# A change to a kernel

A Trainium2 kernel in raw Bass. Each change is traced through the code before it is run; then its result is given, and at the end why.

## The inputs

From the reference program:

~~~python
D_MODEL = 1024
BATCH = 1
SEQ = 512
DEPTH = 2
DEC_BATCH = 8
DEC_SEQ = 8
PAST_LEN = 4096
PAGE_SIZE = 128
N_MIXERS = 2
N_A_LAYERS = (DEPTH + 1) // 2
N_B_LAYERS = DEPTH // 2
CHUNK = 128
A_HEADS = 4
A_WIDTH = 3 * D_MODEL
A_HEAD_DIM = A_WIDTH // A_HEADS
CONV_WIDTH = 3
B_WIDTH = D_MODEL
N_GROUPS = 4
EXPERTS_PER_GROUP = 4
N_EXPERTS = N_GROUPS * EXPERTS_PER_GROUP
TOP_K_INNER = 2
D_EXPERT = D_MODEL // 4
PLE_DIM = 256
LN_EPS = 1e-5
DEEPNORM_ALPHA = (2 * DEPTH) ** 0.25
DEEPNORM_BETA = (8 * DEPTH) ** -0.25
kernel_name = "hybrid_chunkgmlp_shortconv_hmoe_step"
_drawn_inputs = setup_inputs
def setup_inputs(seed: int = 0) -> dict:
    key = jax.random.key(seed)
    ks = jax.random.split(key, 32)
    f32 = jnp.float32
    def nrm(k, shape, scale):
        return jax.random.normal(k, shape, f32) * scale
    return {
        "x_prompt": nrm(ks[0], (BATCH, SEQ, D_MODEL), 1.0),
        "x_sample": nrm(ks[1], (DEC_BATCH, DEC_SEQ, D_MODEL), 1.0),
        "state_conv": nrm(ks[2], (N_B_LAYERS, DEC_BATCH, CONV_WIDTH - 1, B_WIDTH), 1.0),
        "p_prompt": nrm(ks[3], (DEPTH, BATCH, SEQ, PLE_DIM), 1.0),
        "p_sample": nrm(ks[4], (DEPTH, DEC_BATCH, DEC_SEQ, PLE_DIM), 1.0),
        "a_w_in": nrm(ks[5], (N_A_LAYERS, D_MODEL, 2 * A_WIDTH), D_MODEL ** -0.5),
        "a_b_in": nrm(ks[6], (N_A_LAYERS, 2 * A_WIDTH), 0.02),
        "a_ln_g": 1.0 + nrm(ks[7], (N_A_LAYERS, A_WIDTH), 0.05),
        "a_ln_b": nrm(ks[8], (N_A_LAYERS, A_WIDTH), 0.02),
        "a_w_s": nrm(ks[9], (N_A_LAYERS, A_HEADS, CHUNK, CHUNK), 0.5 * CHUNK ** -0.5),
        "a_b_s": 1.0 + nrm(ks[10], (N_A_LAYERS, A_HEADS, CHUNK), 0.1),
        "a_w_out": nrm(ks[11], (N_A_LAYERS, A_WIDTH, D_MODEL), DEEPNORM_BETA * A_WIDTH ** -0.5),
        "b_w_in": nrm(ks[12], (N_B_LAYERS, D_MODEL, 3 * B_WIDTH), D_MODEL ** -0.5),
        "b_conv_w": nrm(ks[13], (N_B_LAYERS, CONV_WIDTH, B_WIDTH), CONV_WIDTH ** -0.5),
        "b_w_out": nrm(ks[14], (N_B_LAYERS, B_WIDTH, D_MODEL), DEEPNORM_BETA * B_WIDTH ** -0.5),
        "ln1_g": 1.0 + nrm(ks[15], (DEPTH, D_MODEL), 0.05),
        "ln1_b": nrm(ks[16], (DEPTH, D_MODEL), 0.02),
        "ln2_g": 1.0 + nrm(ks[17], (DEPTH, D_MODEL), 0.05),
        "ln2_b": nrm(ks[18], (DEPTH, D_MODEL), 0.02),
        "moe_w_group": nrm(ks[19], (DEPTH, D_MODEL, N_GROUPS), D_MODEL ** -0.5),
        "moe_b_group": nrm(ks[20], (DEPTH, N_GROUPS), 0.01),
        "moe_w_expert": nrm(ks[21], (DEPTH, D_MODEL, N_EXPERTS), D_MODEL ** -0.5),
        "moe_b_expert": nrm(ks[22], (DEPTH, N_EXPERTS), 0.01),
        "moe_w_gate_up": nrm(ks[23], (DEPTH, N_EXPERTS, D_MODEL, 2 * D_EXPERT), D_MODEL ** -0.5),
        "moe_w_down": nrm(ks[24], (DEPTH, N_EXPERTS, D_EXPERT, D_MODEL), DEEPNORM_BETA * D_EXPERT ** -0.5),
        "ple_w_gate": nrm(ks[25], (DEPTH, D_MODEL, D_MODEL), D_MODEL ** -0.5),
        "ple_b_gate": nrm(ks[26], (DEPTH, D_MODEL), 0.02),
        "ple_w_proj": nrm(ks[27], (DEPTH, PLE_DIM, D_MODEL), DEEPNORM_BETA * PLE_DIM ** -0.5),
    }
def setup_inputs(seed=0):
    import zlib
    import numpy as np
    out = dict(_drawn_inputs(seed))
    spreads = {}
    factors = {'a_ln_b': 2.884, 'moe_b_group': 24.546, 'moe_b_expert': 20.254, 'ple_b_gate': 8.0}
    for name, (base, spread) in spreads.items():
        noise = np.random.default_rng([zlib.crc32(name.encode()), seed]).standard_normal(out[name].shape)
        drawn = base * np.exp(spread * noise) if base else spread * noise
        out[name] = __import__('jax').numpy.asarray(drawn.astype(out[name].dtype))
    for name, factor in factors.items():
        out[name] = (out[name] * factor).astype(out[name].dtype)
    return out
~~~

## The kernel

This version passes the check below. Parts that the changes do not touch are left out, as marked.

~~~python
import concourse.bass as bass
from concourse import mybir
from contextlib import ExitStack
P = 128
D = 1024
KT = D // P
TP, TS = 512, 64
T = TP + TS
NT = 5
HALF = T // 2
AW = 3072
NH = 4
NE = 16
F = 256
# ... lines 15 to 19 left out
UNIT = 2048
# ... lines 21 to 31 left out
U_E = [U_P[0] + 4, 0]
EU = 3 * NE
U_G = [U_E[0] + EU, 0]
# ... lines 35 to 38 left out
U_G[1] = U_E[1] + EU
# ... lines 40 to 56 left out
        self.eng, self.sem, self.base, self.k, self.it, self.per = eng, sem, 0, 0, 0, 0
    def enter(self, it, per):
        self.base, self.it, self.per, self.k = self.base + self.k, it, per, 0
    def leave(self, n):
        assert self.k == self.per, (self.k, self.per)
        self.base, self.k, self.it, self.per = self.base + self.per * n, 0, 0, 0
# ... lines 63 to 66 left out
def trunk(nc, x_in, outs):
# ... lines 68 to 86 left out
    def at(name, shape, dt, off):
        return nc.alloc_sbuf_tensor_at(name, shape, dt, offset=off)
# ... lines 89 to 98 left out
    whi = new("w_hi", [P, 4, UNIT], f32r)
    wlo = new("w_lo", [P, 4, UNIT], f32r)
# ... lines 101 to 109 left out
    iota = new("iota", [P, P])
# ... lines 111 to 113 left out
    earlier = new("earlier_or_equal", [P, 4, 4])
# ... lines 115 to 134 left out
    w_slot = new("slot_weight", [P, 4])
# ... lines 136 to 138 left out
    S0 = top[0]
# ... lines 140 to 164 left out
    wr = at("w_router", [P, KT, 20], f32, S0 + 43520)
    wrp = at("w_router_hi_lo", [P, KT, RW], f32r, S0 + 44160)
    br = at("b_router", [P, 20], f32, S0 + 46208)
    lgT = at("logits_turned", [RW, 3 * P], f32, S0 + 46304)
    o_sb = at("y_rows", [P, NT, D], f32, S0 + 23040)
    def xh(name, shape, dt, off):
        n = 4
        for s in shape[1:]:
            n *= s
        assert XH0 + off + n <= XH1, name
        return at(name, shape, dt, XH0 + off)
    lnp = xh("ln_params", [P, 2, D], f32, 0)
    p_tok = xh("p_tok", [P, NT, PLE], f32, 8192)
    pThi = xh("pT_hi", [P, 2, T], f32r, 13312)
    pTlo = xh("pT_lo", [P, 2, T], f32r, 17920)
    hTh = [xh("x1T_hi0", [P, KT, P], f32r, 22528), xh("x1T_hi1", [P, KT, P], f32r, 8192)]
    hTl = [xh("x1T_lo0", [P, KT, P], f32r, 26624), xh("x1T_lo1", [P, KT, P], f32r, 30720)]
    xoff = [0]
    def xt(name, shape, dt=f32):
# ... lines 184 to 189 left out
        return at(name, shape, dt, S0 + 18432 + off)
    moff = [4 * UNIT]
    def mid(name, shape, dt=f32):
# ... lines 193 to 198 left out
        return at(name, shape, dt, XT0 + off)
    toff = [34816]
    def tail(name, shape, dt=f32):
# ... lines 202 to 207 left out
        return at(name, shape, dt, XH0 + off)
    koff = [2 * 4 * UNIT]
    def kept(name, shape, dt=f32):
# ... lines 211 to 216 left out
        return at(name, shape, dt, XT0 + off)
    raw_more = at("w_raw_more", [P, 2, UNIT], f32, XT0)
# ... lines 219 to 223 left out
    last_at = kept("last_places", [P, 4, 2])
# ... lines 225 to 246 left out
    xg = xh("x_gathered", [P, 2, D], f32, 0)
    zero = at("zero_rows", [P, D], f32, S0 + 18432)
    eTh = xh("xgT_hi", [P, D], f32r, 8192)
    eTl = xh("xgT_lo", [P, D], f32r, 28672)
    act_a = xh("expert_act", [P, 2, F], f32, 16384)
    aTh = xh("expert_actT_hi", [P, F], f32r, 18432)
    aTl = xh("expert_actT_lo", [P, F], f32r, 19456)
# ... lines 254 to 260 stand in the diff
            return xg[0:n, :, :]
        return (raw_more[0:n, 1, :] if i == 0 else raw[0:n, (2, 1, 3)[i - 2], :]).rearrange("p (k d) -> p k d", k=2)
    def yrows(i, n, k):
        return yrows_of(i, n)[:, k, :]
    ctx = ExitStack()
    with ctx:
        ps = ctx.enter_context(nc.psum_tensor("ps", [P, 8, 512], f32))
        def sem(name):
            return ctx.enter_context(nc.semaphore(name))
# ... lines 270 to 278 left out
        eu_used = sem("expert_unit_used")
# ... lines 280 to 303 left out
        n2_turn, n2_scaled, xp_hi, xp_lo = sem("rows_turned_n2"), sem("x2_scaled"), sem("x_part_hi_ready"), sem("x_part_lo_ready")
        xtp, eth_ok, etl_ok = sem("xg_turned"), sem("xgT_hi_ready"), sem("xgT_lo_ready")
        si_ok, a_ok, at_ok, ath_ok, atl_ok = sem("silu_done"), sem("a_ready"), sem("a_turned"), sem("aT_hi_ready"), sem("aT_lo_ready")
# ... lines 307 to 313 stand in the diff
        past_t, last_ok, last_t, last_cp, cs_st = sem("past_turned"), sem("last_ready"), sem("last_turned"), sem("last_copied"), sem("conv_state_stored")
        out_t, out_a, out_d, out_st = sem("out_turned"), sem("out_copied_act"), sem("out_copied_dve"), sem("rows_stored")
        dch, pch = sem("vector_chain"), sem("pool_chain")
# ... lines 317 to 324 left out
        def w4(w, j, k, c0, n=P):
            return w[:, (j + turn_of[0]) % 4, k * 512 + c0:k * 512 + c0 + n]
# ... lines 327 to 362 left out
        def raw_slot(d):
            for l in range(DEPTH):
# ... lines 365 to 367 left out
                if 0 <= e < EU:
                    return (1, 2, 3, 4, 0)[e] if e < 5 else (1, 2, 3, 5, 4, 0)[(e - 5) % 6]
                if EU <= e < EU + 4:
                    return (2, 3, 0, 1)[e - EU]
# ... lines 372 to 386 left out
        def loads_of_slot(d, it=0, step=0):
            per = 6 if any(U_E[l] <= d < U_G[l] for l in range(DEPTH)) else 4
# ... lines 389 to 392 left out
        def dn_unit(s):
            return 3 * s + 4 if s < NE - 1 else EU - 1
        def tiles_through(d):
# ... lines 396 to 401 left out
            for u0, m0 in ((U_G[1], M_G[1] + KT), (U_P[1], M_P[1]), (U_CH, M_CH), (U_G[0], M_G[0] + KT), (U_P[0], M_P[0])):
                if d >= u0:
                    return m0 + 2 * (d - u0 + 1)
        def wait_used(eng, d, it=0, step=0):
            for l in range(DEPTH):
# ... lines 407 to 410 left out
                if U_E[l] + 4 <= d < U_G[l] + 4:
                    eng.wait_ge(eu_used, it * step + (EU * l + d - U_E[l] - 3))
# ... lines 413 to 420 left out
        LAST_BANK = (4, 6)
        def down_bank(s):
            return 4 if s < NE - 1 else 2
# ... lines 424 to 433 left out
        def _(sp):
# ... lines 435 to 466 left out
            for l in range(DEPTH):
# ... lines 468 to 484 left out
                def load_step(s, it=None):
# ... lines 486 to 489 left out
                    if s:
                        expert_load(dn_unit(s - 1), d_src[at_ - 1, :, :].rearrange("(p k) c -> p k c", p=P), D, it)
# ... lines 492 to 497 left out
                    load_step(s)
                def gate_load(j):
# ... lines 500 to 507 stand in the diff
                    sp.wait_ge(split_done, U_E[l] + EU)
                    sp.wait_ge(ov[l]["idxcopied"], 1)
# ... lines 510 to 523 left out
                    sp.dma_start(yrows_of(i, tok(i)), y_rows[P * i:P * i + tok(i)]).then_inc(yg_ld[i], 16)
                for par in range(2):
                    sp.wait_ge(y_st[par], 16 * (NE // 2 * (l + 1) - 1))
# ... lines 527 to 532 stand in the diff
                for par in range(2):
                    sp.wait_ge(y_st[par], 16 * (NE // 2) * (l + 1))
                sp.wait_ge(split_done, U_G[l] + 1)
                rows_load(2)
                rows_load(3)
                sp.wait_ge(split_done, U_G[l] + 2)
                rows_load(4)
                sp.wait_ge(zq_ok, NT * l + 4)
                gate_load(3)
                if l == 0:
                    sp.wait_ge(zq_ok, NT)
                if l == 0:
                    sp.wait_ge(split_done, U_CH)
                    with sp.Fori(0, 2) as it:
                        for j in range(4):
                            load_unit(0, j, cols8(bw_in, it * 512 + (D * (1 + j % 2) + 256 * (j // 2))), shape=256,
# ... lines 549 to 554 left out
            for u, (i, h) in enumerate(OUT_UNITS):
# ... lines 556 to 563 left out
        def _(pool):
# ... lines 565 to 582 left out
            pool.iota(iota[:, :], pattern=[[1, P]], base=0, channel_multiplier=0, allow_small_or_imprecise_dtypes=True)
# ... lines 584 to 587 left out
            pool.iota(thresholds[:, :], pattern=[[CAP, 4]], base=CAP, channel_multiplier=0, allow_small_or_imprecise_dtypes=True)
            pool.iota(ovf_base[:, :], pattern=[[-P, NE]], base=NE * CAP - CAP, channel_multiplier=0, allow_small_or_imprecise_dtypes=True)
            pool.iota(iota_e[:, :], pattern=[[P, NE]], base=0, channel_multiplier=0, allow_small_or_imprecise_dtypes=True)
            ch.link(pool.iota(rowval[:, :, :], pattern=[[-T, 2], [-P, NT]], base=2 * T, channel_multiplier=-1, allow_small_or_imprecise_dtypes=True))
# ... lines 592 to 609 left out
            def vparams(r, out=gb):
                for n, name in enumerate(("a_ln_g", "a_ln_b")):
# ... lines 612 to 649 left out
            for l in range(DEPTH):
                pool.wait_ge(mt_done, M_P[l] - KT)
                for n, g in enumerate((x_in["ln1_g"], x_in["ln1_b"])):
                    pool.dma_start(lnp[:, n, :], g[l:l + 1, :].to_broadcast([P, D])).then_inc(ln_ld, 16)
# ... lines 654 to 670 left out
                def scatter(s, par, sem_):
                    rows = row_late[:, s - NE + 2:s - NE + 3] if NE - 2 <= s < NE else row_idx[:, s:s + 1]
                    pool.indirect_dma_start(out=y_dram[l][:, :], out_offset=bass.IndirectOffsetOnAxis(ap=rows, axis=0),
                                            in_=y_sb[:, par, :], in_offset=None, bounds_check=2 * T - 1, oob_is_err=False).then_inc(sem_, 16)
                def expert_rows(s):
                    pool.wait_ge(y_cp, NE * l + s + 1)
# ... lines 677 to 717 left out
        def _(act):
            def hi(d, it=0, step=0):
                assert step % 4 == 0
                act.wait_ge(wld[raw_slot(d)], loads_of_slot(d, it, step))
                wait_used(act, d, it, step)
                act.activation(unit_of(whi, d), raw_unit(d), ACT.Copy).then_inc(hi_done, 1)
            for i in range(NT):
                act.wait_ge(tr_done, TR_IN + i + 1)
                for b in range(2):
                    src = ps[:, turned_bank(TR_IN + i) + b, :].rearrange("p (k t) -> p k t", t=P)[:, :, 0:tok(i)]
                    dst = xhi[:, 0:KT * T].rearrange("p (k t) -> p k t", t=T)[:, 4 * b:4 * b + 4, P * i:P * i + tok(i)]
                    act.activation(dst, src, ACT.Copy).then_inc(xhi_ok, 1)
                if i == 0:
                    act.wait_ge(fh_ld, 16)
                    act.activation(whi[:, 0, 0:UNIT // 2], raw[:, 0, 0:UNIT // 2], ACT.Copy).then_inc(fh_ok, 1)
                    act.wait_ge(wld[0], 16)
                    act.activation(whi[:, 0, UNIT // 2:], raw[:, 0, UNIT // 2:], ACT.Copy).then_inc(hi_done, 1)
# ... lines 735 to 737 left out
            act.activation(xsp[:, :, 0, :], xcols(xhi, TP, T).bitcast(f32), ACT.Copy).then_inc(xsp_ok, 1)
# ... lines 739 to 749 left out
            act.activation(xT[:, 0:KT * T], xT[:, 0:KT * T], ACT.Copy, scale=ALPHA).then_inc(xs_scaled, 1)
            act.wait_ge(const_ok, 1)
            act.activation(ones_r[:, :], ones[:, :], ACT.Copy).then_inc(ones_ok, 1)
# ... lines 753 to 756 left out
            hi(U_A + 2)
            act.wait_ge(rs_ok, 1)
            act.activation(rstd[:, :], rstd[:, :], ACT.Sqrt).then_inc(sq_ok, 1)
            def a_round(r, it, step, split):
                for fl in range(ROUND):
# ... lines 762 to 769 left out
                    act.activation(ghi[:, fl, :], gf[:, fl % 2, :], ACT.Copy).then_inc(gh_done, 1)
# ... lines 771 to 774 left out
            a_round(0, 0, 0, lambda j: hi(U_A + j + AHEAD))
            with act.Fori(0, AR - 2) as it:
                a_round(1, it, 1, lambda j: hi(U_A + 4 + j + AHEAD, it, 4))
            a_round(AR - 1, 0, 0, lambda j: hi(U_P[0] - 4 + j + AHEAD) if j < 3 else None)
# ... lines 779 to 782 left out
            for l in range(DEPTH):
                def p_hi(g):
                    act.wait_ge(p_turn, 3 * l + g + 1)
                    dst, src = p_parts(pThi, g)
                    act.activation(dst, src, ACT.Copy).then_inc(ph_ok, 1)
                def rows_hi(i):
# ... lines 789 to 791 left out
                    act.activation(hTh[i % 2][:, :, 0:tok(i)], turned(i), ACT.Copy).then_inc(hh_ok, 1)
                def last_rows_hi():
                    act.wait_ge(r_mm, NT * l + NT - 2)
                    for h, (turned_ok, done) in enumerate(((ht_half, hh_half), (ht_ok, hh_ok))):
                        act.wait_ge(turned_ok, (l + 1) if h == 0 else NT * (l + 1))
                        act.activation(hTh[0][:, 4 * h:4 * h + 4, 0:TS], turned_half(h), ACT.Copy).then_inc(done, 1)
                def proj_out(mo):
                    act.wait_ge(mt_done, M_P[l] + PROJ_ORDER.index(mo) + 1)
                    act.activation(halves(ppT[:, mo, :]), pair(mo % 2), ACT.Copy).then_inc(pp_done, 1)
                def xT_hi(s, it=0, step=0, bank=2):
                    q = it * (2 * step) + 2 * (NE * l + s)
                    for b in range(2):
                        act.wait_ge(xtp, q + (b + 1))
                        act.activation(eTh[:, 512 * b:512 * b + 512], ps[:, bank + b, :], ACT.Copy).then_inc(eth_ok, 1)
# ... lines 806 to 811 left out
                hi(U_P[l] + 2)
                hi(U_P[l] + 3)
                p_hi(2)
                rows_hi(1)
                hi(U_E[l])
                def logits_copy(g):
# ... lines 818 to 821 left out
                    act.activation(lgT[:, 0:n], ps[0:RW, 6 + g, 0:n], ACT.Copy).then_inc(lt_cp, 1)
# ... lines 823 to 832 left out
                hi(U_E[l] + 1)
                proj_out(3)
                proj_out(2)
                hi(U_E[l] + 2)
# ... lines 837 to 840 left out
                act.activation(ex[:, :, :], ex[:, :, :], ACT.Exp).then_inc(r_ex_ok, 1)
                act.wait_ge(r_ex, 2 * l + 2)
# ... lines 843 to 855 stand in the diff
                        hi(U_E[l] + e, it, 3 * step)
                    else:
                        hi(U_G[l] + e - EU)
                def moe_step(s, it=0, step=0):
# ... lines 860 to 866 left out
                    act.wait_ge(eu_used, it * (3 * step) + (EU * l + gu_unit(s) + 2))
                    act.activation(act_a[:, 0, :], ps[:, 0, 0:F], ACT.Silu, scale=1 / ALPHA).then_inc(si_ok, 1)
# ... lines 869 to 874 left out
                    act.activation(aTh[:, :], ps[:, 1, 0:F], ACT.Copy).then_inc(ath_ok, 1)
# ... lines 876 to 886 left out
                with act.If(n > 0):
                    o = ov[l]
                    act.wait_ge(y_st[1], 16 * (NE // 2 * (l + 1) - 1))
                    with act.Fori(0, OVF) as i:
                        act.wait_ge(o["product"], i * 4 + 1)
                        act.activation(eTf[:, :].rearrange("p (b t) -> p b t", b=2), ps[:, 4:6, :], ACT.Copy).then_inc(o["evicted"], 1)
                        act.wait_ge(o["product"], i * 4 + 2)
                        act.activation(act_a[:, 0, :], ps[:, 0, 0:F], ACT.Silu, scale=1 / ALPHA).then_inc(o["evicted"], 1)
                        act.wait_ge(o["product"], i * 4 + 3)
                        act.activation(aTf[:, :], ps[:, 1, 0:F], ACT.Copy).then_inc(o["evicted"], 1)
# ... lines 897 to 903 stand in the diff
                    t = tok(i)
                    act.wait_ge(zm_ok, NT * l + i + 1)
                    act.activation(yrows(i, t, 0), xtok[0:t, i, :], ACT.Square, bias=mv[0:t, i, 0:1], accum_out=zsum[0:t, i, 1:2]).then_inc(zq_ok, 1)
                def std_of(i):
                    t = tok(i)
                    act.wait_ge(zq_ok, NT * l + i + 1)
                    act.activation(rstd[0:t, i:i + 1], zsum[0:t, i, 1:2], ACT.Sqrt, bias=eps[0:t, 0:1], scale=1.0 / D).then_inc(sq_ok, 1)
                def norm(i):
                    t = tok(i)
                    act.wait_ge(rs_ok, 1 + n2 + i + 1)
                    act.activation(xtok[0:t, i, :], xtok[0:t, i, :], ACT.Identity, bias=nmr[0:t, i:i + 1], scale=rstd[0:t, i:i + 1]).then_inc(nz_ok, 1)
                def x_hi(c0, c1, k0=0, k1=KT):
                    act.activation(xcols(xhi, c0, c1, k0, k1), xcols(xT, c0, c1, k0, k1), ACT.Copy).then_inc(xp_hi, 1)
                def scale(i):
                    t, b = tok(i), turned_bank(TR_N2[l] + i)
                    act.wait_ge(n2_turn, NT * l + i + 1)
                    for k in range(4, KT):
                        c = KT * l + k
                        ins = act.activation(xk(xT, k, P * i, t), ps[:, b + k // 4, (k % 4) * P:(k % 4) * P + t], ACT.Identity,
                                             bias=cols[:, C_B2 + c:C_B2 + c + 1], scale=cols[:, C_G2 + c:C_G2 + c + 1])
# ... lines 924 to 936 left out
                def out_copy(u):
                    i, h = OUT_UNITS[u]
                    act.wait_ge(out_t, u + 1)
                    act.activation(o_sb[0:tok(i), i, 512 * h:512 * h + 512], out_bank(u)[0:tok(i), :], ACT.Copy).then_inc(out_a, 1)
# ... lines 941 to 945 left out
                std_of(1)
                scale(0)
# ... lines 948 to 953 stand in the diff
                squares(3)
                std_of(3)
                scale(2)
                tile_hi(2)
                hi(U_G[l] + 3)
                squares(4)
                std_of(4)
                scale(3)
# ... lines 962 to 964 left out
                scale(4)
                tile_hi(4)
                for q in range(2, GQ):
                    gate(q)
                    if l == 0:
                        if q in (9, 11, 13):
                            hi(U_CH + (q - 9) // 2)
# ... lines 972 to 983 left out
                if l == 0:
# ... lines 985 to 987 left out
                    for jj in range(4):
                        for m in range(2):
# ... lines 990 to 992 left out
                            act.activation(c_sb[:, m, :], joined(m), ACT.Copy).then_inc(c_ok, 1)
                        hi(U_CH + 2 * jj + AHEAD)
                        hi(U_CH + 2 * jj + 1 + AHEAD)
                    for r in range(BR):
                        for fl in range(ROUND):
                            q = ROUND * (AR + r) + fl
                            act.wait_ge(gm_done, q + 1)
                            act.activation(ghi[:, fl, :], gf[:, fl % 2, :], ACT.Copy).then_inc(gh_done, 1)
                            if r < BR - 1 or fl < 3:
                                hi(U_B + 4 * r + fl + AHEAD)
                        if r == 0:
                            act.wait_ge(last_t, 1)
                            act.activation(last_o[:, :].rearrange("p (b t) -> p b t", b=2), ps[0:18, 6:8, :],
                                           ACT.Copy).then_inc(last_cp, 1)
        @block.vector
        def _(dve):
            ch = Chain(dve, dch)
            def lo(d, it=0, step=0):
                dve.wait_ge(hi_done, it * step + (d + 1))
                dve.tensor_tensor(unit_of(wlo, d), raw_unit(d), unit_of(whi, d).bitcast(f32), ALU.subtract).then_inc(split_done, 1)
            for i in range(NT):
                for b in range(2):
# ... lines 1015 to 1017 left out
                    dve.tensor_tensor(low, src, h.bitcast(f32), ALU.subtract).then_inc(xlo_ok, 1)
                if i == 0:
                    for c, s in ((fh_ok, slice(0, UNIT // 2)), (hi_done, slice(UNIT // 2, UNIT))):
                        dve.wait_ge(c, 1)
                        dve.tensor_tensor(wlo[:, 0, s], raw[:, 0, s], whi[:, 0, s].bitcast(f32), ALU.subtract).then_inc(fh_ok if c is fh_ok else split_done, 1)
# ... lines 1023 to 1094 left out
            def g_low(q, fl):
                dve.wait_ge(gh_done, q + 1)
                dve.tensor_tensor(glo[:, fl, :], gf[:, fl % 2, :], ghi[:, fl, :].bitcast(f32), ALU.subtract).then_inc(gl_done, 1)
# ... lines 1098 to 1118 left out
            def router_weights(l):
# ... lines 1120 to 1123 left out
                dve.tensor_tensor(wrp[:, :, 20:40], wr[:, :, :], wrp[:, :, 0:20].bitcast(f32), ALU.subtract).then_inc(gw_ok, 1)
# ... lines 1125 to 1138 left out
            for l in range(DEPTH):
# ... lines 1140 to 1149 left out
                def norm_of(i):
# ... lines 1151 to 1153 left out
                    dve.scalar_tensor_tensor(out=xtok[0:t, i, :], in0=ps[0:t, b:b + 2, :].rearrange("p b t -> p (b t)"), scalar=mv[0:t, i, 0:1],
                                             in1=lnp[0:t, 0, :], op0=ALU.subtract, op1=ALU.mult).then_inc(rs_ok, 1)
# ... lines 1156 to 1160 left out
                def norm_last():
                    i, b = NT - 1, rows_bank(NT - 1)
                    dve.wait_ge(st_ok, NT * (l + 1))
                    dve.scalar_tensor_tensor(out=xtok[0:TS, i, :], in0=ps[0:TS, b:b + 2, :].rearrange("p b t -> p (b t)"), scalar=mv[0:TS, i, 0:1],
                                             in1=lnp[0:TS, 0, :], op0=ALU.subtract, op1=ALU.mult).then_inc(rs_ok, 1)
# ... lines 1166 to 1168 left out
                    for h, done in enumerate((nz_half, nz_ok)):
                        c = slice(512 * h, 512 * h + 512)
                        dve.scalar_tensor_tensor(out=xtok[0:TS, i, c], in0=xtok[0:TS, i, c], scalar=rstd[0:TS, i:i + 1], in1=lnp[0:TS, 1, c],
                                                 op0=ALU.mult, op1=ALU.add).then_inc(done, 1)
                def p_low(g):
                    dve.wait_ge(ph_ok, 3 * l + g + 1)
                    dst, src = p_parts(pTlo, g)
                    dve.tensor_tensor(dst, src, p_parts(pThi, g)[0].bitcast(f32), ALU.subtract).then_inc(pl_ok, 1)
                def rows_lo(i):
                    dve.wait_ge(hh_ok, NT * l + i + 1)
                    dve.tensor_tensor(hTl[i % 2][:, :, 0:tok(i)], turned(i), hTh[i % 2][:, :, 0:tok(i)].bitcast(f32), ALU.subtract).then_inc(hl_ok, 1)
                def last_rows_lo():
                    for h, (hi_ok, done) in enumerate(((hh_half, hl_half), (hh_ok, hl_ok))):
                        dve.wait_ge(hi_ok, (l + 1) if h == 0 else NT * (l + 1))
                        dve.tensor_tensor(hTl[0][:, 4 * h:4 * h + 4, 0:TS], turned_half(h), hTh[0][:, 4 * h:4 * h + 4, 0:TS].bitcast(f32),
                                          ALU.subtract).then_inc(done, 1)
# ... lines 1185 to 1266 left out
                dve.scalar_tensor_tensor(out=idx[:, 0:NE], in0=shift[:, 0:NE], scalar=float(T), in1=row_v, op0=ALU.add, op1=ALU.subtract).then_inc(idx_ok, 1)
# ... lines 1268 to 1274 left out
                dve.tensor_tensor(wide[0:1, :, :], incl[0:1].unsqueeze(1).to_broadcast([1, OVF, NE]),
                                  iota[0:1, 0:OVF].unsqueeze(2).to_broadcast([1, OVF, NE]), ALU.is_le)
# ... lines 1277 to 1280 left out
                ch.link(dve.scalar_tensor_tensor(out=last_at[:, 0, :], in0=shift[:, NE - 2:NE], scalar=float(T), in1=late_v, op0=ALU.add, op1=ALU.subtract))
                dve.tensor_scalar(last_at[:, 1, :], last_at[:, 0, :], -float(P), None, ALU.add)
                ch.link(dve.tensor_scalar(last_at[:, 2, :], last_at[:, 0, :], PA - 0.5, 2.0 * T, ALU.is_lt, ALU.mult))
                ch.link(dve.tensor_tensor(last_at[:, 3, :], last_at[:, 2, :], late_v, ALU.add))
                dve.tensor_scalar(row_zero[:, :], last_at[:, 3, :], -1.0, 4.0 * T, ALU.mult, ALU.add)
                dve.scalar_tensor_tensor(out=row_late[:, :], in0=last_at[:, 2, :], scalar=2.0 * T, in1=late_v, op0=ALU.add, op1=ALU.subtract)
# ... lines 1287 to 1290 left out
                dve.tensor_tensor(ex[:, :, :], grp, gm[:, 0, :].unsqueeze(2).to_broadcast([P, NT, 4]), ALU.subtract).then_inc(r_ex, 1)
                def xT_lo(s, it=0, step=0, bank=2):
                    q = it * (2 * step) + 2 * (NE * l + s)
                    for b in range(2):
                        dve.wait_ge(eth_ok, q + (b + 1))
                        dve.tensor_tensor(eTl[:, 512 * b:512 * b + 512], ps[:, bank + b, :], eTh[:, 512 * b:512 * b + 512].bitcast(f32),
                                          ALU.subtract).then_inc(etl_ok, 1)
# ... lines 1298 to 1303 left out
                dve.tensor_tensor(gm[:, 1, :], top[:, 1, :], top[:, 0, :], ALU.subtract).then_inc(r_ex, 1)
# ... lines 1305 to 1315 left out
                dve.tensor_tensor(w_lastr[:, :, :, 2:4], w_last[:, :, :, :], w_lastr[:, :, :, 0:2].bitcast(f32), ALU.subtract).then_inc(w_ok, 1)
                def expert_lo(e, it, step):
                    if e < EU:
                        lo(U_E[l] + e, it, 3 * step)
                    else:
                        lo(U_G[l] + e - EU)
                def moe_step(s, it=0, step=0):
# ... lines 1323 to 1335 left out
                    dve.tensor_tensor(aTl[:, :], ps[:, 1, 0:F], aTh[:, :].bitcast(f32), ALU.subtract).then_inc(atl_ok, 1)
# ... lines 1337 to 1340 left out
                        moe_step(s, it, 4)
                dve.wait_ge(wsl_ok, l + 1)
                dve.wait_ge(w_ok, l + 1)
# ... lines 1344 to 1352 stand in the diff
                n = dve.value_load(n_ovf[0:1, 0:1], min_val=0, max_val=OVF)
                with dve.If(n > 0):
                    o = ov[l]
                    och = Chain(dve, o["chain"])
                    och.link(dve.tensor_tensor(nov[:, 2, :], incl, nov[:, 0, :], ALU.subtract))
# ... lines 1358 to 1373 left out
                    for k in range(2):
                        for i in range(NT):
                            q = NT * k + i
                            dve.tensor_scalar(bmat[:, q, :], iota[:, NE:NE + OVF], pmd[:, 2, k, i:i + 1], rowval[:, k, i:i + 1], ALU.is_equal, ALU.mult)
                            ins = dve.tensor_scalar(amat[:, k, i, :], iota[:, :], pmd[:, 1, k, i:i + 1], None, ALU.is_equal)
# ... lines 1379 to 1382 left out
                    dve.scalar_tensor_tensor(out=idx[:, NE:], in0=shift[:, NE:], scalar=float(T), in1=ovf_v, op0=ALU.add, op1=ALU.subtract)
# ... lines 1384 to 1389 left out
                def row_mean(i):
                    t = tok(i)
                    dve.tensor_scalar(mv[0:t, i, 0:1], zsum[0:t, i, 0:1], -1.0 / D, None, ALU.mult).then_inc(zm_ok, 1)
# ... lines 1393 to 1401 left out
                def add_last(i):
                    b = LAST_BANK[i]
                    dve.wait_ge(ol_done, 2 * l + i + 1)
# ... lines 1405 to 1410 stand in the diff
                    if i:
                        dve.reciprocal(rstd[0:t, i:i + 1], rstd[0:t, i:i + 1]).then_inc(rs_ok, 1)
# ... lines 1413 to 1425 left out
                def x_low(n, c0, c1, k0=0, k1=KT):
                    dve.wait_ge(xp_hi, XPH * l + n)
                    dve.tensor_tensor(xcols(xlo, c0, c1, k0, k1), xcols(xT, c0, c1, k0, k1), xcols(xhi, c0, c1, k0, k1).bitcast(f32),
                                      ALU.subtract).then_inc(xp_lo, 1)
                def tile_low(i):
                    x_low(i, P * i, P * i + tok(i))
                def first_part_low():
# ... lines 1433 to 1436 left out
                    dve.tensor_tensor(xcols(xlo, 0, PA, 0, 4), xcols(xT, 0, PA, 0, 4), xcols(xhi, 0, PA, 0, 4).bitcast(f32),
                                      ALU.subtract).then_inc(xp_lo, 1)
# ... lines 1439 to 1445 left out
                def out_copy(u):
                    i, h = OUT_UNITS[u]
# ... lines 1448 to 1454 stand in the diff
                rstd2(0)
                add_last(1)
# ... lines 1457 to 1462 left out
                lo(U_G[l] + 1)
# ... lines 1464 to 1466 left out
                lo(U_G[l] + 2)
# ... lines 1468 to 1473 left out
                lo(U_G[l] + 3)
# ... lines 1475 to 1495 left out
                if l == 0:
                    for n, (k0, k1) in enumerate(((0, 4), (4, 7), (7, KT))):
# ... lines 1498 to 1543 left out
        def _(pe):
# ... lines 1545 to 1582 left out
            def v_half(n, a, i, ks=range(4)):
                j = 2 * (n % 2) + a
                for k in ks:
                    first, final = a == 0 and k == 0, a == 1 and k == 3
                    wh, wl = w4(whi, j, k, 0, 512), w4(wlo, j, k, 0, 512)
# ... lines 1588 to 1673 left out
            def out_tiles(gl_n, pair_sem, pair_n, o0, d):
# ... lines 1675 to 1680 left out
                for mo in range(2):
                    dense_tile(mo, 2, P * mo, ROUND, w4, ghi, glo, gview, ROUND - 1, ROUND).then_inc(mt_done, 1)
                for mo in range(2, KT):
# ... lines 1684 to 1686 left out
                    dense_tile(mo % 2, 2 + mo // 4, P * (mo % 4), ROUND, w4, ghi, glo, gview).then_inc(mt_done, 1)
            def out_rows(l, gl_n, pair_sem, pair_n, d):
# ... lines 1689 to 1695 left out
                def row_products(i, h, ks):
                    c0, n = P * i, tok(i)
                    for k in ks:
                        out = ps[0:n, rows_bank(i) + h, :]
                        th, tl = ghi[:, k, c0:c0 + n], glo[:, k, c0:c0 + n]
                        wh, wl = w4(whi, 2 + h, k, 0, 512), w4(wlo, 2 + h, k, 0, 512)
# ... lines 1702 to 1730 left out
                def last_turns():
                    pe.wait_ge(hl_ok, NT * l + NT - 1)
                    for h, (normed, done) in enumerate(((nz_half, ht_half), (nz_ok, ht_ok))):
# ... lines 1734 to 1736 left out
                        ins.then_inc(done, 1)
# ... lines 1738 to 1839 left out
            def proj_half(l, mo, h, k0=0, k1=2):
                if h == 0:
                    pe.wait_ge(split_done, U_P[l] + mo // 2 + 1)
                return products(ps[:, 2 * (mo % 2) + h, 0:HALF], [(wp(whi, mo // 2, k, P * (mo % 2)), wp(wlo, mo // 2, k, P * (mo % 2)),
# ... lines 1844 to 1854 left out
            for l in range(DEPTH):
                turn_of[0] = l + 1
                def gate_up(s, it=0, step=0):
# ... lines 1858 to 1861 left out
                    for a in range(2):
                        e = gu_unit(s) + a
                        pe.wait_ge(split_done, it * (3 * step) + (U_E[l] + e + 1))
                        for k in range(4):
                            xs = [x[:, (4 * a + k) * P:(4 * a + k) * P + P] for x in (eTh, eTl)]
                            ws = [w4(w, e, k, 0, 512) for w in (whi, wlo)]
# ... lines 1868 to 1870 left out
                        ins.then_inc(eu_used, 1)
                def down(s, it=0, step=0):
                    q = it * step + (NE * l + s)
                    pe.wait_ge(atl_ok, q + 1)
                    if s < NE - 1 and (l or s or step):
# ... lines 1876 to 1889 stand in the diff
                    pe.wait_ge(a_ok, q + 1)
                    if l or s or step:
# ... lines 1892 to 1905 left out
                def slot_weights():
                    pe.wait_ge(w_ok, l + 1)
                    for k in range(2):
                        for i in range(NT):
# ... lines 1910 to 1925 stand in the diff
                gate_up(0)
                pe.wait_ge(pp_done, KT * (l + 1))
# ... lines 1928 to 1937 left out
                with pe.If(n > 0):
# ... lines 1939 to 1945 left out
                    pe.wait_ge(y_cp, NE * (l + 1) - 1)
                    with pe.Fori(0, OVF) as i:
# ... lines 1948 to 1963 left out
                                ins = pe.matmul(ps[:, 4 + h, :], aTf[:, k * P:k * P + P], wdn[:, k, 512 * h:512 * h + 512],
                                                start=(k == 0), stop=(k == 1))
# ... lines 1966 to 1973 stand in the diff
                    if i >= 2:
                        pe.wait_ge(n2_scaled, NT * l + i - 1)
# ... lines 1976 to 1980 left out
                def part_products(out, j, m, c0, c1, ks=range(KT)):
                    return products(out, [(w8(whi, j, k, P * m), w8(wlo, j, k, P * m), xk(xhi, k, c0, c1 - c0), xk(xlo, k, c0, c1 - c0)) for k in ks],
                                    ks[0] == 0, ks[-1] == KT - 1)
                def gate(q):
                    (c0, c1), mo = PARTS[q // KT], q % KT
                    if q < KT and mo % 2 == 0:
                        pe.wait_ge(split_done, U_G[l] + mo // 2 + 1)
# ... lines 1988 to 2034 left out
                if l == 0:
# ... lines 2036 to 2043 left out
                    for jj in range(4):
                        for part in range(2):
                            pe.wait_ge(split_done, U_CH + 2 * jj + part + 1)
                            if jj == 0 and part == 0:
# ... lines 2048 to 2052 left out
                                for n, ks in enumerate((range(0, 4), range(4, 7), range(7, KT))):
# ... lines 2054 to 2096 left out
    arrays, ins, outs = {}, {}, []
# ... lines 2098 to 2100 left out
        ins[name] = nc.dram_tensor(f"in_{name}", a.shape, _mybir.dt.from_np(a.dtype), kind="ExternalInput").ap()
# ... lines 2102 to 2106 left out
~~~

## The check

Each version is built for the chip and then run in the instruction-level simulator with its race detector on. The run must end, and the outputs must be finite and agree with the reference within bounds. A version can fail by a data race, a semaphore race, a deadlock, NaN or inf, wrong values, a read of memory that it has not written, or a refusal by the build. The simulator fills memory that was never written with NaN and refuses most reads of bytes that still belong to an earlier tile.

## Change 1, to the kernel above

~~~diff
--- before.py
+++ after.py
@@ -254,7 +254,10 @@
     y_sb = xh("expert_y", [P, 2, D], f32, 20480)
     eTf = xh("xgT_full", [P, D], f32, 4096)
     aTf = xh("expert_actT_full", [P, F], f32, 32768)
-    ohw = at("last_onehot", [P, 2, 2, P], f32, S0 + 20992)
+    ohw = at("late_onehot_weighted", [P, 2, P], f32, S0 + 20992)
+    oh_last = at("last_onehot", [P, 2, P], f32r, S0 + 22016)
+    ylh = xh("last_y_hi", [P, D], f32r, 8192)
+    yll = xh("last_y_lo", [P, D], f32r, 28672)
     odn = xh("ovf_w_down", [P, 2, D], f32, 8192)
     def yrows_of(i, n):
         if i == 1:
@@ -307,7 +310,9 @@
         y_cp, y_st = sem("y_copied"), [sem("y_stored0"), sem("y_stored1")]
         ov = [{n: sem(f"ovf_{n}{l}") for n in ("chain", "onehot", "idx", "idxcopied", "a", "stored", "product", "evicted")} for l in range(DEPTH)]
         w_ok, side_st, wsl_ok, ohw_ok = sem("weights_ready"), sem("zeros_stored"), sem("slot_weights"), sem("last_onehot_ready")
-        y_half, ol_done = sem("last_y_half_copied"), sem("last_rows_summed")
+        y_half, ol_done = sem("last_y_half_product"), sem("last_rows_summed")
+        y_first = sem("last_y_half_copied")
+        ylh_ok, yll_ok = sem("last_y_hi_ready"), sem("last_y_lo_ready")
         n2_act = sem("x2_scaled_act")
         sg_ok, pe_ok = sem("gate_ready"), sem("layer_done")
         c_ok, cx_ok = sem("c_copied"), sem("cx_ready")
@@ -500,8 +505,7 @@
                     sp.wait_ge(split_done, U_E[l] + EU + (-5, -4, -1, 0)[j])
                     sp.dma_start(raw_unit(U_G[l] + j).rearrange("p (k c) -> p k c", c=256),
                                  cols8(x_in["ple_w_gate"][l], 256 * j)).then_inc(wld[raw_slot(U_G[l] + j)], 16)
-                for j in range(2):
-                    gate_load(j)
+                gate_load(0)
                 sp.wait_ge(ovf_ok, l + 1)
                 n = sp.value_load(n_ovf[0:1, 0:1], min_val=0, max_val=OVF)
                 with sp.If(n > 0):
@@ -527,6 +531,7 @@
                 sp.wait_ge(side_st, 32 * (l + 1))
                 sp.wait_ge(split_done, U_E[l] + EU - 3)
                 rows_load(0)
+                gate_load(1)
                 sp.wait_ge(xtp, 2 * NE * (l + 1))
                 rows_load(1)
                 gate_load(2)
@@ -843,13 +848,20 @@
                 act.activation(gm[:, 1, :], gm[:, 1, :], ACT.Exp).then_inc(r_ex_ok, 1)
                 proj_out(KT - 1)
                 def y_out(s, it=0, step=0):
-                    act.wait_ge(eu_used, it * (3 * step) + (EU * l + dn_unit(s) + 1))
                     if l or s >= 2 or step:
                         act.wait_ge(y_st[s % 2], it * (8 * step) + 16 * ((NE // 2) * l + s // 2))
                     if s == NE - 1:
-                        for h, done in enumerate((y_half, y_cp)):
+                        for h, done in enumerate((y_first, y_cp)):
+                            if h == 0:
+                                act.wait_ge(y_half, l + 1)
+                                act.wait_ge(ohw_ok, l + 1)
+                            else:
+                                act.wait_ge(eu_used, EU * (l + 1))
                             act.activation(y_sb[:, 1, 512 * h:512 * h + 512], ps[:, down_bank(s) + h, :], ACT.Copy).then_inc(done, 1)
+                            act.wait_ge(done, l + 1 if h == 0 else NE * (l + 1))
+                            act.activation(ylh[:, 512 * h:512 * h + 512], y_sb[:, 1, 512 * h:512 * h + 512], ACT.Identity, scale=w_slot[:, 1:2]).then_inc(ylh_ok, 1)
                         return
+                    act.wait_ge(eu_used, it * (3 * step) + (EU * l + dn_unit(s) + 1))
                     act.activation(y_sb[:, s % 2, :].rearrange("p (b t) -> p b t", b=2), ps[:, 4:6, :], ACT.Copy).then_inc(y_cp, 1)
                 def expert_hi(e, it, step):
                     if e < EU:
@@ -897,7 +909,6 @@
                         act.wait_ge(o["product"], i * 4 + 4)
                         act.activation(y_sb[:, 1, :].rearrange("p (b t) -> p b t", b=2), ps[:, 4:6, :], ACT.Copy).then_inc(o["evicted"], 1)
                         act.wait_ge(o["stored"], i * 16 + 16)
-                hi(U_G[l] + 1)
                 y_out(NE - 1)
                 n2 = 2 * NT * l + NT
                 def squares(i):
@@ -948,6 +959,7 @@
                 scale(1)
                 act.wait_ge(n2_act, NT * l + 2)
                 x_hi(0, PA, 4, KT)
+                hi(U_G[l] + 1)
                 hi(U_G[l] + 2)
                 squares(2)
                 std_of(2)
@@ -1344,9 +1356,9 @@
                 ch.link(dve.tensor_copy(w_slot[:, :], ps[:, 7, 256:260]))
                 ch.link(dve.tensor_tensor(w_slot[:, 0:2], w_slot[:, 0:2], w_slot[:, 2:4], ALU.add))
                 dve.wait_ge(side_st, 32 * (l + 1))
-                for n in range(2):
-                    for i in range(2):
-                        ins = dve.tensor_scalar(ohw[:, n, i, :], iota[:, :], last_at[:, i, n:n + 1], w_slot[:, n:n + 1], ALU.is_equal, ALU.mult)
+                for i in range(2):
+                    dve.tensor_scalar(ohw[:, i, :], iota[:, :], last_at[:, i, 0:1], w_slot[:, 0:1], ALU.is_equal, ALU.mult)
+                    ins = dve.tensor_scalar(oh_last[:, i, :], iota[:, :], last_at[:, i, 1:2], None, ALU.is_equal)
                 ins.then_inc(ohw_ok, 1)
                 for s in range(NE - 2, NE):
                     moe_step(s)
@@ -1405,6 +1417,10 @@
                     ch.link(dve.scalar_tensor_tensor(out=xtok[:, i, :], in0=ps[:, b:b + 2, :].rearrange("p b t -> p (b t)"), scalar=1.0, in1=xtok[:, i, :],
                                                      op0=ALU.mult, op1=ALU.add, accum_out=zsum[:, i, 0:1]))
                     row_mean(i)
+                def last_y_lo(h):
+                    dve.wait_ge(ylh_ok, 2 * l + h + 1)
+                    dve.scalar_tensor_tensor(out=yll[:, 512 * h:512 * h + 512], in0=y_sb[:, 1, 512 * h:512 * h + 512], scalar=w_slot[:, 1:2],
+                                             in1=ylh[:, 512 * h:512 * h + 512].bitcast(f32), op0=ALU.mult, op1=ALU.subtract).then_inc(yll_ok, 1)
                 def rstd2(i):
                     t = tok(i)
                     dve.wait_ge(sq_ok, 1 + n2 + i + 1)
@@ -1448,7 +1464,9 @@
                     dve.wait_ge(out_t, u + 1)
                     dve.tensor_copy(o_sb[0:tok(i), i, 512 * h:512 * h + 512], out_bank(u)[0:tok(i), :]).then_inc(out_d, 1)
                 add_rows(0, 0)
+                last_y_lo(0)
                 add_rows(0, 1)
+                last_y_lo(1)
                 add_rows(1, 0)
                 add_last(0)
                 add_rows(1, 1)
@@ -1876,14 +1894,15 @@
                         pe.wait_ge(y_cp, q)
                     e = dn_unit(s)
                     pe.wait_ge(split_done, it * (3 * step) + (U_E[l] + e + 1))
-                    for a in range(2):
-                        for h in range(2):
-                            out = ps[:, down_bank(s) + h, :]
-                            th, tl = aTh[:, P * a:P * a + P], aTl[:, P * a:P * a + P]
-                            wh, wl = [w4(w, e, 2 * a + h, 0, 512) for w in (whi, wlo)]
-                            pe.matmul(out, th, wh, start=(a == 0), stop=False)
-                            pe.matmul(out, th, wl, start=False, stop=False)
-                            ins = pe.matmul(out, tl, wh, start=False, stop=(a == 1))
+                    for a, h in ((0, 0), (0, 1), (1, 0), (1, 1)) if s < NE - 1 else ((0, 0), (1, 0), (0, 1), (1, 1)):
+                        out = ps[:, down_bank(s) + h, :]
+                        th, tl = aTh[:, P * a:P * a + P], aTl[:, P * a:P * a + P]
+                        wh, wl = [w4(w, e, 2 * a + h, 0, 512) for w in (whi, wlo)]
+                        pe.matmul(out, th, wh, start=(a == 0), stop=False)
+                        pe.matmul(out, th, wl, start=False, stop=False)
+                        ins = pe.matmul(out, tl, wh, start=False, stop=(a == 1))
+                        if s == NE - 1 and a == 1 and h == 0:
+                            ins.then_inc(y_half, 1)
                     ins.then_inc(eu_used, 1)
                 def turn_act(s, it=0, step=0):
                     q = it * step + (NE * l + s)
@@ -1910,16 +1929,21 @@
                             ins = pe.matmul(ps[:, 7, 256:384].rearrange("p (a e) -> p a e", e=4), amat[:, k, i, :],
                                             w_lastr[:, k, i, :].unsqueeze(1).to_broadcast([P, 32, 4]), start=(k == 0 and i == 0), stop=(k == 1 and i == NT - 1))
                     ins.then_inc(wsl_ok, 1)
+                def late_rows(i):
+                    if i == 0:
+                        pe.wait_ge(ohw_ok, l + 1)
+                        pe.wait_ge(y_cp, NE * l + NE - 1)
+                    for h in range(2):
+                        pe.matmul(ps[:, LAST_BANK[i] + h, :], ohw[:, i, :], y_sb[:, 0, 512 * h:512 * h + 512], start=True, stop=False)
                 def last_rows(i):
-                    for n in range(2):
-                        if i == 0 and n == 0:
-                            pe.wait_ge(ohw_ok, l + 1)
-                            pe.wait_ge(y_cp, NE * l + NE - 1)
-                        for h in range(2):
-                            if i == 0 and n == 1:
-                                pe.wait_ge(y_half, l + 1) if h == 0 else pe.wait_ge(y_cp, NE * (l + 1))
-                            ins = pe.matmul(ps[:, LAST_BANK[i] + h, :], ohw[:, n, i, :], y_sb[:, n, 512 * h:512 * h + 512],
-                                            start=(n == 0), stop=(n == 1))
+                    for h in range(2):
+                        out = ps[:, LAST_BANK[i] + h, :]
+                        if i == 0:
+                            pe.wait_ge(ylh_ok, 2 * l + h + 1)
+                        pe.matmul(out, oh_last[:, i, :], ylh[:, 512 * h:512 * h + 512], start=False, stop=False)
+                        if i == 0:
+                            pe.wait_ge(yll_ok, 2 * l + h + 1)
+                        ins = pe.matmul(out, oh_last[:, i, :], yll[:, 512 * h:512 * h + 512], start=False, stop=True)
                     ins.then_inc(ol_done, 1)
                 pe.wait_ge(pp_done, KT * (l + 1) - 1)
                 pe.wait_ge(ovf_ok, l + 1)
@@ -1966,8 +1990,9 @@
                         ins.then_inc(o["product"], 1)
                         pe.wait_ge(o["evicted"], i * 4 + 4)
                 moe_step(NE)
-                last_rows(0)
-                last_rows(1)
+                for i in range(2):
+                    late_rows(i)
+                    last_rows(i)
                 def n2_turn_rows(i):
                     if i >= 2:
                         pe.wait_ge(n2_act, NT * l + i - 1)
~~~

### Trace

1. Hunks in order.
 - Buffers: `ohw` shrinks to [P,2,P]; new `oh_last` (f32r) at S0+22016, `ylh` at XH0+8192, `yll` at XH0+28672.
 - Semaphores: new `y_first`, `ylh_ok`, `yll_ok`; `y_half` passes from ACT to PE.
 - SP: `gate_load(1)` moves from before the overflow block to after `rows_load(0)`.
 - ACT `y_out`: the last expert gets its own waits and a scaled f32r copy into `ylh`.
 - ACT: `hi(U_G[l] + 1)` moves from before `y_out(NE - 1)` to just before `hi(U_G[l] + 2)`.
 - DVE: one-hots split into weighted (late expert) and plain (last expert).
 - DVE: new `last_y_lo(h)`, called twice among the `add_rows`.
 - PE `down`: for s = 15, order (0,0),(1,0),(0,1),(1,1), with `y_half` on the third matmul of (1,0).
 - PE: `last_rows` splits into `late_rows` and `last_rows`, banks 4,5 and 6,7.

2. Bytes of the one-hots. `ohw` is 2·128·4 = 1024 bytes, S0+20992 to 22016; `oh_last` is another 1024, to 23040. The old tensor was 2048 bytes over the same range, and `o_sb` starts at S0+23040. `zero` covers S0+18432 to 22528 and so overlaps both. The writes come after `dve.wait_ge(side_st, 32 * (l + 1))`, which covers the zero stores. Nothing new is touched.

3. Bytes of `ylh` and `yll`. `ylh` is XH0+8192 to 12288, exactly `eTh`; `yll` is XH0+28672 to 32768, exactly `eTl`. Can ACT write `ylh` while PE still reads `eTh` in `gate_up(15)`? ACT's h = 0 branch waits `y_half, l + 1`, incremented by a matmul of `down(15)`. That matmul follows `gate_up(15)` in PE order, and the skill's TensorE page says matmuls complete in program order. DVE's `xT_lo` read of `eTh` fed `etl_ok`, ahead of `gate_up`. DVE writes `yll` only after `ylh_ok`, so the same chain covers `eTl`.

4. Other tenants of those bytes. `odn` (8192 to 16384) is used by PE in the overflow block, which stands before `moe_step(NE)`. The overflow products therefore precede `y_half`. `xg`, used for tile 1's gathered rows, ends at 8192. `aTf` starts at 32768. `p_tok`, `hTh[1]` and `hTl[0]` return in layer 1. The hTh and hTl writes come after layer 0's PE work, of which `last_rows` is part. The `p_tok` load for layer 1 is in left-out lines, so its wait cannot be read. `lnp` beside it waits for `mt_done`, a count far past layer 0's last rows.

5. PE `down(15)`. Banks 2 and 3. Order: bank 2 a = 0 (start), bank 2 a = 1 (stop, `y_half`), bank 3 a = 0, bank 3 a = 1 (stop, `eu_used`). Each bank gets one start and one stop. `ins.then_inc(y_half, 1)` and `ins.then_inc(eu_used, 1)` land on different instructions. For s < 15 the tuple order equals the old nest, so those experts are unchanged. ACT reads bank 2 while PE writes bank 3: different banks, no collision. ACT reads bank 3 only after `eu_used >= EU * (l + 1)`, the final matmul. Eviction and production never meet in a bank.

6. ACT `y_out(15)`, l = 0. It waits `y_st[1] >= 16*7`, so the scatter of s = 13 from `y_sb[:,1]` is done. An overflow's store is covered by `o["stored"]`. It then waits `y_half >= 1` and `ohw_ok >= 1`, and copies bank 2 with `y_first`. It waits its own `y_first >= 1` before the Identity reads `y_sb`, so the same-engine read after write is guarded. For h = 1: `eu_used >= 48`, copy with `y_cp`, wait `y_cp >= 16`, scale. For l = 1 the targets are 2, 2, 96, 32. `y_cp` keeps one increment per expert.

7. Is `w_slot` settled for ACT? DVE writes it through `ch.link` twice, then reads it for the one-hots, and the last of these increments `ohw_ok`. `ch.link` orders the writes before the one-hots, and ACT waits `ohw_ok`. DVE's later read of `w_slot` is of a finished value.

8. Does `ohw_ok` cover all four one-hot writes? Only the last instruction increments it, and DVE is strict FIFO; the replaced loop had one increment on the last of four writes as well. A later DVE instruction starts after the previous pipeline flush, and PE and ACT wait for the last. The operands are legal: [P,1] scalars, SBUF inputs, f32r written as the output dtype.

9. DVE `last_y_lo`. It reads `y_sb[:,1]`, `w_slot` and `ylh` bitcast to f32, after `ylh_ok >= 2l + h + 1`; ACT had waited for the copy before that increment. It writes y·w − hi as f32r. All f32r matmul operands are written as f32r: `oh_last` by DVE, `ylh` by ACT, `yll` by DVE.

10. Values. Before: sum over p of onehot·w[p]·y[p]. Now the plain one-hot multiplies hi + lo of w[p]·y[p], with the same scalar column 1 and `last_at[:, i, 1:2]`. `ohw` keeps column 0 for expert 14. `late_rows` opens each bank with `start=True, stop=False`; `last_rows` adds hi (no start) and lo (`stop=True`). Every element of the bank has been written by the fp32 matmul, so the bits are set and the adds accumulate. i = 0 uses banks 4 and 5, i = 1 uses 6 and 7; no other group opens in them between.

11. PE waits. `late_rows(0)` waits `ohw_ok` and `y_cp >= NE*l + 15`, so `y_out(14)` has left banks 4 and 5. `last_rows(0)` waits `ylh_ok` and `yll_ok` at 2l+1, then 2l+2. For i = 1 no wait is needed, since PE has seen both. `add_last(0)` waits `ol_done` 2l+1 and reads 4 and 5 while PE writes 6 and 7.

12. Cycle through DVE? DVE runs `add_rows(0,0)`, `last_y_lo(0)`, `add_rows(0,1)`, `last_y_lo(1)`. The rows of tile 0 come from `rows_load(0)`, which needs `y_st` for 7 scatters per parity, side stores and splits through expert unit 44; none needs `last_rows`. `last_y_lo` needs ACT's `y_out(15)`, which needs PE's `down(15)`, whose weights DVE split earlier. PE waits `yll_ok` after `down(15)`. No ring.

13. Moved gate unit 1. Raw slot 3 was last used by e = 43 ((43−5)%6 = 2, slot 3), and the load waits `split_done` for 44 units. The wait before `rows_load(0)` is already 45. Slot 3 is next filled by `rows_load(4)`, after `split_done >= U_G[l] + 2`. `hi_done` order remains U_G+1, then U_G+2, so counts hold. `wait_used` asks for `eu_used` 46, long met.

14. Could the late `hi(U_G+1)` close a ring? DVE's `lo(U_G+1)` waits for it, and it now follows `scale(1)` on ACT. That needs `n2_turn`, hence `rstd2(1)`. DVE prints `rstd2(0)` and `add_last(1)` before `lo(U_G[l] + 1)`; lines 1457 to 1462 between are left out, so `rstd2(1)` there is not seen. In the passing version `hi(U_G+2)` already stood after `scale(1)`, so `rstd2(1)` lies no later than line 1466, before `lo(U_G+2)`. The PE turn of tile 1 has no `n2_scaled` wait (`if i >= 2`), and ACT's `x_hi` needs only `n2_act`. The remaining doubt is the three lines 1464 to 1466. Rows 4 wait for that split but tiles 0 and 1 do not.

15. Forecast. Nothing printed fails. The riskiest access is ACT's write of `ylh` over `eTh`, closed by `act.wait_ge(y_half, l + 1)` on a matmul after `gate_up(15)`. The remaining risks are a deadlock through the unseen DVE lines, and a race on the unseen `p_tok` load. The expectation is a pass.

Verdict before the run: it passes the check (chance of passing: 82 in 100).

### Result

The version passed the check. It also gave the right result on a Trainium2 chip.

## Why change 1 passed

A near version failed with a data race:

~~~text
PsumBankConflict: PSUM bank conflict (core 0): DVE READ(ps) and the earlier Activation READ(ps) both use PSUM bank 2, partitions 0-31, and nothing orders them: the earlier instruction is Activation instruction #292 and engine DVE is only synchronized with Activation instructions through #290.
Prior Instruction I-2141 : ACT Activation wait:S[y_stored1]>=112 out=[dt.float32@expert_y_157_set+1024:[[2048, 128], [1, 1024]]] in=[dt.float32@ps_set+1024:[[4096, 128], [1, 1024]], 0, 1, 0] func=ActivationFunctionType.Copy  update:S[y_copied]++1
[cut]
~~~

From that version to this one (the hunks that bear on the fault; one other is left out):

~~~diff
--- before.py
+++ after.py
@@ -848,10 +849,18 @@
                 proj_out(KT - 1)
                 def y_out(s, it=0, step=0):
-                    act.wait_ge(eu_used, it * (3 * step) + (EU * l + dn_unit(s) + 1))
                     if l or s >= 2 or step:
                         act.wait_ge(y_st[s % 2], it * (8 * step) + 16 * ((NE // 2) * l + s // 2))
                     if s == NE - 1:
-                        act.activation(y_sb[:, 1, :].rearrange("p (b t) -> p b t", b=2), ps[:, 2:4, :], ACT.Copy).then_inc(y_cp, 1)
+                        for h, done in enumerate((y_first, y_cp)):
+                            if h == 0:
+                                act.wait_ge(y_half, l + 1)
+                                act.wait_ge(ohw_ok, l + 1)
+                            else:
+                                act.wait_ge(eu_used, EU * (l + 1))
+                            act.activation(y_sb[:, 1, 512 * h:512 * h + 512], ps[:, down_bank(s) + h, :], ACT.Copy).then_inc(done, 1)
+                            act.wait_ge(done, l + 1 if h == 0 else NE * (l + 1))
+                            act.activation(ylh[:, 512 * h:512 * h + 512], y_sb[:, 1, 512 * h:512 * h + 512], ACT.Identity, scale=w_slot[:, 1:2]).then_inc(ylh_ok, 1)
                         return
+                    act.wait_ge(eu_used, it * (3 * step) + (EU * l + dn_unit(s) + 1))
                     act.activation(y_sb[:, s % 2, :].rearrange("p (b t) -> p b t", b=2), ps[:, 4:6, :], ACT.Copy).then_inc(y_cp, 1)
                 def expert_hi(e, it, step):
@@ -901,11 +910,4 @@
                         act.activation(y_sb[:, 1, :].rearrange("p (b t) -> p b t", b=2), ps[:, 4:6, :], ACT.Copy).then_inc(o["evicted"], 1)
                         act.wait_ge(o["stored"], i * 16 + 16)
-                act.wait_ge(ohw_ok, l + 1)
-                for h in range(2):
-                    if h == 0:
-                        act.wait_ge(y_half, l + 1)
-                    else:
-                        act.wait_ge(eu_used, EU * (l + 1))
-                    act.activation(ylh[:, 512 * h:512 * h + 512], ps[:, 2 + h, :], ACT.Identity, scale=w_slot[:, 1:2]).then_inc(ylh_ok, 1)
                 y_out(NE - 1)
                 n2 = 2 * NT * l + NT
@@ -1418,5 +1420,5 @@
                 def last_y_lo(h):
                     dve.wait_ge(ylh_ok, 2 * l + h + 1)
-                    dve.scalar_tensor_tensor(out=yll[:, 512 * h:512 * h + 512], in0=ps[:, 2 + h, :], scalar=w_slot[:, 1:2],
+                    dve.scalar_tensor_tensor(out=yll[:, 512 * h:512 * h + 512], in0=y_sb[:, 1, 512 * h:512 * h + 512], scalar=w_slot[:, 1:2],
                                              in1=ylh[:, 512 * h:512 * h + 512].bitcast(f32), op0=ALU.mult, op1=ALU.subtract).then_inc(yll_ok, 1)
                 def rstd2(i):
~~~

The easiest place to break is banks 2 and 3, which hold the last expert's down product and feed both `y_sb` and the high/low split. The PSUM skill page decides the case: two engines may not access one bank and quadrant at once, and a ScalarE read with a VectorE read counts.

In the near version `last_y_lo` read `in0=ps[:, 2 + h, :]`, released by the `ylh_ok` of the Identity for that half. `y_out(NE - 1)` then issued one Copy of `ps[:, 2:4, :]`, after both Identities. Nothing ordered DVE with that Copy. The message names it as Activation #292, writing `expert_y` under `wait:S[y_stored1]>=112`, with DVE synchronized only through #290, likely the first Identity. The DVE instruction is not printed; `last_y_lo(0)` is likely.

Here `in0=y_sb[:, 1, 512 * h:512 * h + 512]` takes DVE off the bank. ACT alone evacuates both banks, copying each half first. `act.wait_ge(done, l + 1 if h == 0 else NE * (l + 1))` precedes the Identity that raises `ylh_ok`, so DVE also finds that half of `y_sb[:,1]` complete. ACT reads bank 2 after `y_half` while PE fills bank 3.

The trace in hindsight. The forecast was right. Step 9 decided it: DVE reads `y_sb[:,1]` after `ylh_ok`, and ACT had waited for the copy. Step 8 overreaches where it says that a later DVE instruction starts after the previous pipeline flush: the skill's VectorE page says that an instruction that is not held starts earlier, and that the flush is no data-visibility fence. What remains of that step is its other grounds, that only the last instruction increments and DVE is strict FIFO, and that the passing version also had one increment on the last of four writes. Step 4 leaves out `hTl[1]`, which starts at XH0+30720 and so shares bytes with `yll`; its sentence on the hTl writes covers that buffer too. Recounted: 112 for `y_st[1]`, targets 2, 2, 96 and 32 for layer 1, slot 3 for unit 43 and for gate unit 1, `yll` ending at 32768.

The gap is that step 5 weighs ACT against PE on banks 2 and 3, and no step weighs ACT against DVE there, where the near version failed. Step 15 ranks `ylh` over `eTh` first.

Steps 4 and 14 rested on left-out lines, the `p_tok` wait and the place of `rstd2(1)`. Step 3 also leans on unseen `gate_up` waits. The pass settles these for the simulator, and the chip run gave the right result.

To carry over. When a PSUM result gains a second consumer on another engine, check every pair of accesses to that bank, read with read included. A semaphore raised by an earlier read does not cover a later read of the same bank by the same engine.
